# Four conditioned transformer layers with GQA, HGRN, MLA and FFN

A Trainium2 kernel in Tile, and a series of changes to it. Each change is traced through the code, then its result is given.

The kernel runs its own Python twice: a recording pass with `Fake` objects logs the order in which weights are wanted, and the building pass uses that log to prefetch them. Each logged weight row is loaded by DMA into a `raw` slot, split on ScalarE and VectorE into a high and a low float32r tile of tag `s`, and multiplied on TensorE into one of eight `ps` banks. Modulation vectors `mod` and gains `mA` are produced a little at a time by the generators `ada_first`, which `run` advances, and `ada_steps`, which the layer 0 `gqa` and `ffn` advance between their own steps. Normalised inputs `h` for the next sublayer are written by steps queued in `self.hooks`, which run between output tiles, between the matmul groups of `proj_f_first` and `proj_t_first`, or at a `flush`. All semaphores are generated from the order in which the code reads and writes tiles, and each tag has a fixed number of slots: 27 `s`, 14 `t`, 24 `m`, 6 `raw` and 8 `ps`.

## The inputs

The reference program's inputs, by name, type and shape:

~~~text
x: float32 [1, 256, 1024]
c: float32 [1, 1024]
ctx: float32 [1, 256, 1024]
c_ctx: float32 [1024]
w_ada: float32 [4, 1024, 6144]
b_ada: float32 [4, 6144]
norm_mix: float32 [4, 1024]
norm_ffn: float32 [4, 1024]
ffn_w_in: float32 [4, 1024, 6144]
ffn_conv_w: float32 [4, 3, 6144]
ffn_conv_b: float32 [4, 6144]
ffn_w_out: float32 [4, 3072, 1024]
gqa_w_in: float32 [2, 1024, 4096]
gqa_q_norm: float32 [2, 128]
gqa_k_norm: float32 [2, 128]
gqa_w_out: float32 [2, 2048, 1024]
hgrn_w_in: float32 [1, 1024, 5120]
hgrn_out_norm: float32 [1, 128]
hgrn_w_out: float32 [1, 1024, 1024]
hgrn_lower_bounds: float32 [4, 1024]
mla_w_in: float32 [1, 1024, 1056]
mla_q_norm: float32 [1, 768]
mla_kv_norm: float32 [1, 256]
mla_w_qb: float32 [1, 768, 1536]
mla_w_kvb: float32 [1, 256, 2048]
mla_w_out: float32 [1, 1024, 1024]
final_norm: float32 [1024]
~~~

## The kernel

This version passes the check below. Parts that the changes do not touch are left out, as marked.

~~~python
import concourse.bass as bass
import concourse.tile as tile
from concourse import mybir
F32 = mybir.dt.float32
F32R = mybir.dt.float32r
U8 = mybir.dt.uint8
AF = mybir.ActivationFunctionType
ALU = mybir.AluOpType
AX = mybir.AxisListType
PSUM = bass.MemoryType.PSUM
P = 128
D = 1024
SEQ = 256
T = 512
KD = D // P
DEPTH = 4
EPS = 1e-6
N_RAW = 6
LOOKAHEAD = 2
class Fake:
    def __getattr__(self, name):
        return self
    def __call__(self, *a, **k):
        return self
    def __getitem__(self, i):
        return self
    def __enter__(self):
        return self
    def __exit__(self, *a):
        return False
    def __iter__(self):
        return iter(())
    def __add__(self, o):
        return 0
    __radd__ = __add__
class Pair:
    def __init__(self, hi, lo):
        self.hi, self.lo = hi, lo
def view(t, off, dims):
    return bass.AP(tensor=t.tensor, offset=t.offset + off, ap=[list(t.ap[0])] + [list(d) for d in dims])
class Kernel:
# ... lines 42 to 55 left out
    def nm(self, base):
        self.names += 1
        return f"{base}_{self.phase}_{self.names}"
    def S(self, dt=F32R, what="s"):
        return self.spool.tile([P, 2, 512], dt, tag="s", name=self.nm(what))
    def pair(self, w=512, what="s"):
        if w == 512:
            t = self.S(what=what)
            return Pair(t[:, 0, :], t[:, 1, :])
        if self.half is None:
            t = self.S(what=what)
            self.half = Pair(t[:, 1, :w], t[:, 1, w:])
            return Pair(t[:, 0, :w], t[:, 0, w:])
        p, self.half = self.half, None
        return p
# ... lines 71 to 74 left out
    def flush(self):
        while self.hooks:
            self.hook()
    def TT(self, what="t"):
        return self.tpool.tile([P, 512], F32, tag="t", name=self.nm(what))
    def M(self, n=16):
        return self.mpool.tile([P, 16], F32, tag="m", name=self.nm("m"))
    def PS(self, what="ps"):
        return self.ppool.tile([P, 512], F32, tag="ps", name=self.nm(what))
# ... lines 84 to 92 left out
    def raw(self):
        return self.rpool.tile([P, 1024], F32, tag="raw", name=self.nm("raw"))
    def load(self):
        while self.n_dma < len(self.order) and self.raw_out < N_RAW - 2:
# ... lines 97 to 101 left out
            self.raw_out += 1
    def pump(self, ahead):
        self.load()
        while self.n_split < len(self.order) and len(self.splits) < ahead:
            i = self.n_split
            key, ap, n = self.order[i]
            t = self.raws.pop(i)
            hi = self.S(what="wh").rearrange("p a b -> p (a b)")
            lo = self.S(what="wl").rearrange("p a b -> p (a b)")
            self.nc.scalar.activation(hi[:, :n], t[:, :n], AF.Copy)
            self.nc.vector.tensor_tensor(out=lo[:, :n], in0=t[:, :n], in1=hi[:, :n].bitcast(F32), op=ALU.subtract)
            self.splits[i] = (hi, lo)
            self.raw_out -= 1
            self.n_split += 1
            self.load()
    def mm3(self, out, n, wh, wl, xh, xl):
        mm = self.nc.tensor.matmul
        for k in range(n):
            mm(out, wh(k), xh(k), start=(k == 0), stop=False)
            mm(out, wl(k), xh(k), start=False, stop=False)
            mm(out, wh(k), xl(k), start=False, stop=(k == n - 1))
    def split_from(self, pair, src, w=512, rows=P):
        hi, lo = pair.hi[:rows, :w], pair.lo[:rows, :w]
        self.nc.scalar.activation(hi, src, AF.Copy)
        self.nc.vector.tensor_tensor(out=lo, in0=src, in1=hi.bitcast(F32), op=ALU.subtract)
    def rstd_tokens(self, sums, nt, n):
# ... lines 128 to 130 left out
        return r
    def token_sums(self, sq, tiles):
        ps = self.PS("sums")
        for i, t in enumerate(tiles):
# ... lines 135 to 143 left out
    def setup(self):
        nc, io, cp = self.nc, self.io, self.cpool
        def const(name, shape, dt=F32):
            return cp.tile(shape, dt, name=name)
        self.ident = const("ident", [P, P])
        self.ones = const("ones", [P, P])
        self.mhalf = const("mhalf", [P, 16])
        self.sel = const("sel", [P, 8])
        self.cc = const("cc", [P, KD, 32])
        self.x = [const(f"x{k}", [P, T]) for k in range(KD)]
        self.cb = const("cb", [P, 2, D])
        self.bada = const("bada", [P, DEPTH, 48])
        self.gains = const("gains", [P, 2 * DEPTH + 1, KD])
        self.conv = const("conv", [P, DEPTH, 48, 4])
        self.mod = const("mod", [P, DEPTH, 6, KD, 2])
        self.mA = const("mA", [P, 2 * DEPTH, KD, 2])
        self.cosT = const("cosT", [P, SEQ])
        self.sinT = const("sinT", [P, SEQ])
        self.cosK = const("cosK", [P, 2, P])
        self.sinK = const("sinK", [P, 2, P])
        self.kg = [const(f"kg{j}", [P, P]) for j in range(2)]
        self.qg = const("qg", [P, 2])
        self.cosM = const("cosM", [P, SEQ])
        self.sinM = const("sinM", [P, SEQ])
        self.mg = const("mg", [P, 8])
        self.masks32 = const("masks32", [P, 5, 32], U8)
        self.mask6 = const("mask6", [P, P], U8)
        self.mask5 = const("mask5", [P, P])
        self.id32 = const("id32", [P, 32])
        self.og = const("og", [P, P])
        self.hlb = const("hlb", [P, 8, DEPTH])
        self.lb = const("lb", [P, 8, 2])
        nc.vector.memset(self.ones, 1.0)
        nc.vector.memset(self.mhalf, -0.5)
        nc.scalar.dma_start(out=self.cc, in_=io["cc"])
        nc.scalar.activation(self.cc, self.cc, AF.Silu)
        for k in range(KD):
            nc.scalar.dma_start(out=self.x[k], in_=io["x"][k])
        for t, n in ((self.sel, "sel"), (self.bada, "b_ada"), (self.gains, "gains"), (self.ident, "ident")):
            nc.scalar.dma_start(out=t, in_=io[n])
    def late_setup(self):
        nc, io = self.nc, self.io
        for j in range(2):
            nc.gpsimd.dma_start(out=self.cb[:, j, :], in_=io["cb"][j:j + 1, :].broadcast_to([P, D]))
        nc.scalar.activation(self.cb, self.cb, AF.Silu)
        for j in range(2):
            nc.gpsimd.dma_start(out=self.kg[j], in_=io["kg"][j:j + 1, :].broadcast_to([P, P]))
        for t, n in ((self.cosK, "cosK"), (self.sinK, "sinK"), (self.cosT, "cosT"), (self.sinT, "sinT"), (self.qg, "qg"), (self.conv, "conv"),
                     (self.hlb, "hlb"), (self.cosM, "cosM"), (self.sinM, "sinM"), (self.mg, "mg")):
            nc.gpsimd.dma_start(out=t, in_=io[n])
        nc.gpsimd.dma_start(out=self.og, in_=io["og"][0:1, :].broadcast_to([P, P]))
        nc.gpsimd.dma_start(out=self.id32, in_=io["id32"])
        nc.gpsimd.dma_start(out=self.mask5, in_=io["mask5"])
        m = self.TT()
        nc.gpsimd.dma_start(out=m[:, :160], in_=io["masks32"])
        nc.gpsimd.dma_start(out=m[:, 160:288], in_=io["mask6"])
        nc.gpsimd.tensor_copy(self.masks32.rearrange("p a b -> p (a b)"), m[:, :160])
        nc.gpsimd.tensor_copy(self.mask6, m[:, 160:288])
        self.lower_bounds()
    def lower_bounds(self):
        nc = self.nc
        h = self.hlb
        mx, e, sm = self.M(), self.TT(), self.M()
        ev = e[:, :8 * DEPTH].rearrange("p (a b) -> p a b", b=DEPTH) if not self.fake else e
        nc.vector.tensor_reduce(out=mx[:, :8], in_=h, axis=AX.X, op=ALU.max)
        bc = mx[:, :8].unsqueeze(2).broadcast_to([P, 8, DEPTH]) if not self.fake else mx
        nc.vector.tensor_tensor(out=ev, in0=h, in1=bc, op=ALU.subtract)
        nc.scalar.activation(ev, ev, AF.Exp)
        nc.vector.tensor_reduce(out=sm[:, :8], in_=ev, axis=AX.X, op=ALU.add)
        rc = self.M()
        nc.vector.reciprocal(rc[:, :8], sm[:, :8])
        bc = rc[:, :8].unsqueeze(2).broadcast_to([P, 8, DEPTH]) if not self.fake else rc
        nc.vector.tensor_tensor(out=ev, in0=ev, in1=bc, op=ALU.mult)
        cs = self.M()
# ... lines 218 to 220 left out
    def ada_load(self, i):
        if i < DEPTH * 6 * KD:
            self.ada_raw[i] = self.raw()
            self.nc.sync.dma_start(out=self.ada_raw[i], in_=self.io["w_ada"][i])
    def ada_first(self):
        nc = self.nc
        self.ada_raw = {}
        self.ada_load(0)
        self.ada_load(1)
        for blk in range(2):
            ps = self.PS("ada")
            for k in range(KD):
                i = blk * KD + k
                raw = self.ada_raw.pop(i)
                for g in range(4):
                    nc.tensor.matmul(ps[32 * g:32 * g + 32, :256], self.cc[:, k, :], raw[:, g * 256:(g + 1) * 256],
                                     start=(k == 0), stop=(k == KD - 1), tile_position=(0, 32 * g))
                self.ada_load(i + 2)
                if i == 8:
                    self.ada_end(0, 0, ev)
                yield
            ev = self.TT("ada")
            nc.scalar.activation(ev[:, :256], ps[:, :256], AF.Copy)
        self.ada_end(0, 1, ev)
    def ada_end(self, layer, blk, ev):
        nc = self.nc
        ps = self.PS("adaE")
        for j in range(2):
            nc.tensor.matmul(ps[:, j * 8:(j + 1) * 8], ev[:, j * P:(j + 1) * P], self.sel, start=True, stop=True)
        if self.fake:
            return
        out = self.mod[:, layer, blk].rearrange("p (g j) s -> p j g s", j=2)
        b = self.bada[:, layer, blk * 8:(blk + 1) * 8].rearrange("p (g j) -> p j g", j=2).unsqueeze(3).broadcast_to([P, 2, 4, 2])
        nc.vector.tensor_tensor(out=out, in0=ps[:, :16].rearrange("p (j g s) -> p j g s", j=2, g=4), in1=b, op=ALU.add)
        self.mod_gain(layer, blk)
    def mod_gain(self, layer, blk):
        if blk in (1, 4) and not self.fake:
            w = 2 * layer + (blk == 4)
            gn = self.gains[:, w, :].unsqueeze(2).broadcast_to([P, KD, 2])
            self.nc.vector.scalar_tensor_tensor(out=self.mA[:, w], in0=self.mod[:, layer, blk], scalar=1.0, in1=gn, op0=ALU.add, op1=ALU.mult)
    def ada_steps(self):
        nc = self.nc
        for i in range(2 * KD, DEPTH * 6 * KD):
            layer, blk, k = i // (6 * KD), i // KD % 6, i % KD
            if k == 0:
                acc = [self.M(), self.M()]
            raw = self.ada_raw.pop(i)
            for hf in range(2):
                c = slice(hf * 512, (hf + 1) * 512)
                for s in range(2):
                    nc.vector.scalar_tensor_tensor(out=self.TT("adaj") if s == 0 else raw[:, c], in0=raw[:, c], scalar=1.0, in1=self.cb[:, s, c],
                                                   op0=ALU.mult, op1=ALU.mult, accum_out=acc[hf][:, 2 * k + s:2 * k + s + 1])
                    if (hf, s) == (1, 1):
                        self.ada_load(i + 2)
                        if k == KD - 1:
                            self.ada_sum(layer, blk, acc)
                    yield
        while True:
            yield
    def ada_sum(self, layer, blk, acc):
        if self.fake:
            return
        nc = self.nc
        out = self.mod[:, layer, blk]
        a = [z.rearrange("p (k s) -> p k s", s=2) for z in acc]
        b = self.bada[:, layer, blk * 8:(blk + 1) * 8].unsqueeze(2).broadcast_to([P, KD, 2])
        nc.vector.tensor_tensor(out=out, in0=a[0], in1=a[1], op=ALU.add)
        nc.vector.tensor_tensor(out=out, in0=out, in1=b, op=ALU.add)
        self.mod_gain(layer, blk)
    def vec(self, layer, blk, k, s):
        return self.mod[:, layer, blk, k, s:s + 1]
    def ada(self, n=1):
        for _ in range(n):
            next(self.ada_it)
    def squares(self, k, s, S):
        nc = self.nc
        c = slice(s * SEQ, (s + 1) * SEQ)
        if k == 0:
            nc.scalar.activation(S[:, c], self.x[k][:, c], AF.Square)
        else:
            q = self.TT("sqt")
            nc.scalar.activation(q[:, c], self.x[k][:, c], AF.Square)
            nc.vector.tensor_tensor(out=S[:, c], in0=S[:, c], in1=q[:, c], op=ALU.add)
    def make_h(self, layer, ffn, s, S, h):
        nc = self.nc
        c0 = s * SEQ
        c = slice(c0, c0 + SEQ)
        w = 2 * layer + ffn
        box = []
        def stats():
            sums = self.token_sums(S, (2 * s, 2 * s + 1))
            box.append(self.rstd_tokens(sums[:, :2], 2, D))
        def rows():
            box.append(self.rows_of(box[0], 2))
        def tiles():
            rb = box[1]
            for k in range(KD):
                t = self.TT("ht")[:, :SEQ]
                a, b = self.mA[:, w, k, s:s + 1], self.vec(layer, 3 * ffn, k, s)
                hi, lo = h[k].hi[:, c], h[k].lo[:, c]
                nc.vector.scalar_tensor_tensor(out=t, in0=self.x[k][:, c], scalar=a, in1=rb[:, :SEQ], op0=ALU.mult, op1=ALU.mult)
                nc.scalar.activation(hi, t, AF.Identity, bias=b)
                nc.vector.scalar_tensor_tensor(out=lo, in0=t, scalar=b, in1=hi.bitcast(F32), op0=ALU.add, op1=ALU.subtract)
        return stats, rows, tiles
    def add_to_stream(self, layer, blk, m, ps, streams, S):
        nc = self.nc
        for s in streams:
            c = slice(s * SEQ, (s + 1) * SEQ)
            nc.vector.scalar_tensor_tensor(out=self.x[m][:, c], in0=ps[:, c], scalar=self.vec(layer, blk, m, s), in1=self.x[m][:, c],
                                           op0=ALU.mult, op1=ALU.add)
            if S is not None:
                self.squares(m, s, S)
    def out_tiles(self, layer, blk, tiles, ns, S=None, tail=0, after=None):
        n = len(tiles) - tail
        for m, get in tiles[:n]:
            f = get()
            ps = self.PS("out")
            f(ps[:, :ns * SEQ], 0, ns * SEQ)
            self.add_to_stream(layer, blk, m, ps, range(ns), S)
            self.hook()
        rest = [(m, get()) for m, get in tiles[n:]]
        for s in range(ns):
            for m, f in rest:
# ... lines 344 to 346 left out
                self.hook()
            if after:
                after(s)
    def weights_f(self, key, ap, x, nk=KD, step=P, off=0, got=None):
        hi, lo = got or self.want(key, ap, nk * step)
        w = lambda z: (lambda k: z[:, k * step + off:k * step + off + P])
        def f(out, c0, c1):
            self.mm3(out, nk, w(hi), w(lo), lambda k: x[k].hi[:, c0:c1], lambda k: x[k].lo[:, c0:c1])
        return f
    def proj_f(self, key, ap, x, w=T, nk=KD):
        f = self.weights_f(key, ap, x, nk)
        ps = self.PS("pf")
        f(ps[:, :w], 0, w)
        return ps
    def proj_f_first(self, items, x, ns):
        fs = [self.weights_f(key, ap, x) for key, ap in items]
        out = [self.PS("pf") for _ in items]
        for s in range(ns):
            if s or ns == 1:
                self.flush()
            for f, ps in zip(fs, out):
# ... lines 368 to 379 left out
    def proj_t(self, name, aps, x, out):
        n = len(aps)
        out += [self.PS("pt") for _ in range(4)]
        for i in range(n):
            hi, lo = self.want(name + (i,), aps[i], 1024)
            for t in range(4):
                self.mm_t(out[t], hi, lo, x, t, i, n)
                yield
    def proj_t_first(self, name, aps, x):
        n = len(aps)
# ... lines 390 to 393 left out
                self.flush()
            for i in range(n):
                for t in (2 * s, 2 * s + 1):
                    self.mm_t(out[t], *ws[i], x, t, i, n)
                    self.hook()
        return out
    def ffn_tile(self, layer, j, ps, ns):
        nc = self.nc
        u = self.TT("cvt")
        w = self.conv[:, layer, j]
        nc.scalar.activation(u[:, :ns * SEQ], ps[:, :ns * SEQ], AF.Identity, bias=w[:, 3:4], scale=w[:, 1:2])
        if self.fake:
            return u
        uv = u[:, :ns * SEQ].rearrange("p (s t) -> p s t", s=ns)
        pv = ps[:, :ns * SEQ].rearrange("p (s t) -> p s t", s=ns)
        nc.vector.scalar_tensor_tensor(out=uv[:, :, 1:], in0=pv[:, :, :SEQ - 1], scalar=w[:, 0:1], in1=uv[:, :, 1:], op0=ALU.mult, op1=ALU.add)
        nc.vector.scalar_tensor_tensor(out=uv[:, :, :SEQ - 1], in0=pv[:, :, 1:], scalar=w[:, 2:3], in1=uv[:, :, :SEQ - 1], op0=ALU.mult, op1=ALU.add)
        return u
    def ffn(self, layer, h, ns, after):
        nc = self.nc
        w = ns * SEQ
        S = None
        old = None
        io = self.io
        def item(f, side):
            return ("fi", layer, side, f), io["ffn_w_in"][layer * 48 + side * 24 + f]
        def out_tile(p, g, m):
            return m, lambda: self.weights_f(("fo", layer, p, m), io["ffn_w_out"][(layer * 3 + p) * KD + m], g)
        first = self.proj_f_first([item(f, side) for f in range(3) for side in range(2)][:5], h, ns)
        for p in range(3):
            g = []
            for j in range(KD):
                f = p * KD + j
                us = []
                for side in range(2):
                    ps = first[2 * f + side] if 2 * f + side < 5 else self.proj_f(*item(f, side), h, w)
                    us.append(self.ffn_tile(layer, side * 24 + f, ps, ns))
                    self.ada(4)
                a, v = us
                nc.scalar.activation(a[:, :w], a[:, :w], AF.Silu)
                nc.vector.tensor_tensor(out=v[:, :w], in0=a[:, :w], in1=v[:, :w], op=ALU.mult)
                gp = self.pair(w, "g")
                self.split_from(gp, v[:, :w], w)
                g.append(gp)
                if old is not None:
                    self.out_tiles(layer, 5, [out_tile(p - 1, old, j)], ns)
            old = g
        S = self.TT("S")
        self.out_tiles(layer, 5, [out_tile(2, old, m) for m in range(KD)], ns, S, tail=5 if ns > 1 else 0, after=lambda s: after(s, S, 1))
    def scores(self, q, kt, rows, r, streams):
        nc = self.nc
        mm = nc.tensor.matmul
        res = []
        def group(out, qt, c0, c1):
            qh, ql = q.hi[:rows, qt * P:(qt + 1) * P], q.lo[:rows, qt * P:(qt + 1) * P]
            mm(out, qh, kt.hi[:rows, c0:c1], start=True, stop=False)
            mm(out, ql, kt.hi[:rows, c0:c1], start=False, stop=False)
            mm(out, qh, kt.lo[:rows, c0:c1], start=False, stop=True)
        todo = []
        for qt in range(2):
            ps = self.PS("S")
            group(ps, qt, 0, T)
# ... lines 456 to 474 left out
        for p, (ps, parts) in zip(res, todo):
            for qt, a, b in parts:
                if streams > 1 or qt:
                    nc.vector.tensor_scalar(out=p[:, a:b], in0=p[:, a:b], scalar1=rc[:, qt:qt + 1], scalar2=None, op0=ALU.mult)
                else:
                    nc.scalar.activation(p[:, a:b], p[:, a:b], AF.Copy, scale=rc[:, qt:qt + 1])
# ... lines 481 to 513 left out
    def gqa_keys(self, j, pst):
# ... lines 515 to 522 left out
        for t in range(4):
            a = self.TT("gkt")
            if self.fake:
                kn.append(a)
                continue
            v4 = lambda z: z.rearrange("p (h d) -> p h d", h=4)
            nc.vector.tensor_tensor(out=v4(a), in0=v4(pst[t]), in1=r[:, t * 4:(t + 1) * 4].unsqueeze(2).broadcast_to([P, 4, P]), op=ALU.mult)
            if t < 2:
                c, s = self.kcos[:, t, :], self.ksin[:, t, :]
                u, o = self.TT("gkt"), self.TT("gkt")
                bc = lambda z, n: z.unsqueeze(1).broadcast_to([P, 4, n])
                nc.vector.tensor_tensor(out=v4(o), in0=v4(a), in1=bc(c, P), op=ALU.mult)
                nc.vector.tensor_tensor(out=v4(u)[:, :, 0:64], in0=v4(a)[:, :, 64:128], in1=bc(s[:, 0:64], 64), op=ALU.mult)
# ... lines 536 to 569 left out
    def query_rstd(self, sq, ns, n, scale):
        sums = self.token_sums(sq, range(2 * ns))
        r = self.rstd_tokens(sums[:, :2 * ns], 2 * ns, n)
        rs = self.M()
        self.nc.vector.tensor_scalar(out=rs[:, :2 * ns], in0=r[:, :2 * ns], scalar1=scale, scalar2=None, op0=ALU.mult)
        return rs
    def gqa_values(self, kvh, vt, pt, ns):
# ... lines 577 to 591 left out
    def gqa(self, layer, j, h, ns, after):
        nc = self.nc
        w = ns * SEQ
        W = self.io["gqa_w_in"]
        if not self.fake:
# ... lines 597 to 602 left out
            nc.vector.tensor_tensor(out=self.ksin[:, :, 64:128], in0=self.sinK[:, :, 64:128], in1=g[:, :, 0:64].broadcast_to([P, 2, 64]), op=ALU.mult)
        def keys_values(hf, mid=None):
            base = (j * 2 + hf) * 16
            name = ("gk", layer, hf)
            if hf:
                pk = []
                for _ in self.proj_t(name, [W[base + i] for i in range(4)], h, pk):
                    pass
            else:
                pk = self.proj_t_first(name, [W[base + i] for i in range(4)], h)
            kn = self.gqa_keys(j, pk)
            if mid:
                mid()
            pv = []
            for _ in self.proj_t(("gv", layer, hf), [W[base + 4 + i] for i in range(4)], h, pv):
                pass
            kt = self.gqa_keys_T(kn)
            vt = []
            for t in range(4):
                v = self.pair(512, "v")
                self.split_from(v, pv[t])
                vt.append(v)
            return kt, vt
        kv = {}
        qs, rs, soft, pts, ots = {}, {}, {}, {}, {}
        def query(i):
            hf = i // 8
            ps = self.proj_f(("gq", layer, i), W[(j * 2 + hf) * 16 + 8 + i % 8], h, w)
            qs[i] = self.gqa_query(j, ps, ns)
        def norm(i):
            rs[i] = self.query_rstd(qs[i][1], ns, P, P ** -0.5)
        def score(i):
            kt, vt = kv[i // 8]
            soft[i] = self.scores(qs[i][0], kt[(i % 8) // 2], P, rs[i], ns)
        def flip(i):
            pts[i] = self.transposed(soft.pop(i), True)
        def value(i):
            ots[i] = self.gqa_values((i % 8) // 2, kv[i // 8][1], pts.pop(i), ns)
        def out(qd, S=None, **kw):
            o = [ots.pop(4 * qd + n) for n in range(4)]
            got = {}
            def tile(m):
                def get():
                    c = m // 2
                    if c not in got:
                        got[c] = self.want(("go", layer, qd, c), self.io["gqa_w_out"][(j * 4 + qd) * 4 + c], 1024)
                    return self.weights_f(None, None, o, 4, SEQ, (m % 2) * P, got[c])
                return m, get
            tiles = [tile(m) for m in range(KD)]
            if kw:
                self.out_tiles(layer, 2, tiles, ns, S, **kw)
                return
            for t in tiles:
                self.out_tiles(layer, 2, [t], ns)
                yield
        def run(gen, n=99):
            for _ in range(n):
                next(gen, None)
        def step(i, kind):
            if 0 <= i < 16:
                kind(i)
        kv[0] = keys_values(0)
        for i in range(16):
            query(i)
            if layer == 0:
                self.ada(8)
            if i == 9:
                flip(6)
                value(6)
                flip(7)
                norm(9)
                kv[1] = keys_values(1, lambda: value(7))
                kv.pop(0)
                run(out(1))
                score(8)
                continue
            if i != 10:
                step(i - 3, flip)
            step(i - 1, score)
            norm(i)
            if i != 10:
                step(i - 3, value)
            if i == 7:
                run(out(0))
            if i == 11:
                pass
        score(15)
        o = out(2)
        for i in range(13, 16):
            run(o, 3)
            flip(i)
            if i == 15:
                run(o)
            value(i)
        S = self.TT("S")
        run(out(3, S, tail=KD if ns > 1 else 0, after=lambda s: after(s, S, 1 - s)))
    def mla(self, layer, h, after):
        nc = self.nc
        io = self.io
        H = 16
        Skv, Sq = self.TT("Skv"), self.TT("Sq")
        kvps = []
        first = self.proj_f_first([(("mkv", 0), io["mla_w_in"][6]), (("mkv", 1), io["mla_w_in"][7]), (("mkr",), io["mla_w_kr"][0]),
                                   (("mq", 0), io["mla_w_in"][0]), (("mq", 1), io["mla_w_in"][1])], h, 2)
        for m in range(2):
            ps = first[m]
            raw = self.TT("mlat")
            nc.scalar.activation(raw, ps, AF.Copy)
# ... lines 711 to 716 left out
            kvps.append(raw)
        psr = first[2]
        kr = self.TT("mlat")
        tr = self.TT("mlat")
# ... lines 721 to 724 left out
        NKB = 6
# ... lines 726 to 730 left out
        for m in range(6):
            ps = first[3 + m] if m < 2 else self.proj_f(("mq", m), io["mla_w_in"][m], h)
            if m == 0:
                nc.scalar.activation(Sq, ps, AF.Square)
# ... lines 735 to 757 left out
        def group(g):
            hi, lo = self.want(("mkvb", g), io["mla_w_kvb"][g], 1024)
            for pr in range(2):
                ps = self.PS("mla")
                self.weights_f(None, None, ckv, 2, 512, pr * P, (hi, lo))(ps, 0, T)
                for e in range(2):
                    i = 4 * g + 2 * pr + e
                    b = kbuf[i % NKB]
                    src = ps[e * 64:(e + 1) * 64, :]
                    self.split_from(b, src, rows=64)
                    keys[i] = b
            v = self.S(F32)
            for half in range(2):
                ps = self.PS("mla")
                for tt in range(2):
                    t = 2 * half + tt
                    c = slice(t * P, (t + 1) * P)
                    o = ps[:, tt * SEQ:(tt + 1) * SEQ]
                    self.mm3(o, 2, lambda k: ckv[k].hi[:, c], lambda k: ckv[k].lo[:, c],
                             lambda k: hi[:, k * 512 + 256:(k + 1) * 512], lambda k: lo[:, k * 512 + 256:(k + 1) * 512])
                nc.scalar.activation(v[:, half, :], ps, AF.Copy)
            vals[g] = v
        def query(i):
            ps = self.proj_f(("mqb", i), io["mla_w_qb"][i], cq, nk=6)
            a, t = self.TT("mlat"), self.TT("mlat")
            c = slice(0, SEQ)
            nc.scalar.activation(a[0:64, c], ps[0:64, c], AF.Copy)
            nc.scalar.activation(a[0:96, SEQ:], ps[0:96, SEQ:], AF.Copy)
            nc.vector.tensor_tensor(out=a[64:96, c], in0=ps[64:96, c], in1=self.cosM[64:96, :], op=ALU.mult)
            nc.vector.tensor_tensor(out=t[64:96, c], in0=ps[96:128, c], in1=self.sinM[96:128, :], op=ALU.mult)
            nc.vector.tensor_tensor(out=a[64:96, c], in0=a[64:96, c], in1=t[64:96, c], op=ALU.add)
            q = self.pair(512, "q")
            self.split_from(q, a[:96, :], rows=96)
            qs[i] = q
        def score(i):
            soft[i] = self.scores(qs.pop(i), keys[i], 96, rq, 2)
        def flip(i):
            pts[i] = self.transposed(soft.pop(i), False)
        def value(i):
            v = vals[i // 4]
            ps = self.PS("mla")
            for s in range(2):
                kbs = range(4) if s == 0 else (2, 3)
                for n, kb in enumerate(kbs):
                    for e in range(2):
                        src = pts[i + e][kb // 2] if s == 0 else pts[i + e][2]
                        hd = (i + e) % 4
                        nc.tensor.matmul(ps[64 * e:64 * e + 64, s * SEQ:(s + 1) * SEQ],
                                         v[:, kb // 2, (kb % 2) * SEQ + hd * 64:(kb % 2) * SEQ + (hd + 1) * 64],
                                         src[:, (kb % 2) * SEQ:(kb % 2 + 1) * SEQ],
                                         start=(n == 0), stop=(n == len(kbs) - 1), tile_position=(0, 64 * e))
            ot = self.pair(512, "oT")
            self.split_from(ot, ps)
            ots.append(ot)
            if not self.fake:
                pts.pop(i), pts.pop(i + 1)
        rq = self.query_rstd(Sq, 2, 768, 96.0 ** -0.5)
        def run(gen, n=99):
            for _ in range(n):
                next(gen, None)
# ... lines 818 to 833 left out
        S = self.TT("S")
        run(self.out_half(layer, "mo", io["mla_w_out"], ots, 1, S, tail=KD, after=lambda s: after(s, S, 1 - s)))
    def out_half(self, layer, name, arr, ys, hf, S=None, **kw):
        o = ys[4 * hf:4 * hf + 4]
        got = {}
# ... lines 839 to 852 left out
    def hgrn(self, layer, h, after):
        nc = self.nc
        mm = nc.tensor.matmul
        W = self.io["hgrn_w_in"]
# ... lines 857 to 865 left out
        def gating(b, pg):
# ... lines 867 to 873 left out
            gates[b] = g
        def block(b, first=False):
            base = b * 20
            if first:
                values(b, self.proj_t_first(("hv", b), [W[base + i] for i in range(4)], h))
            else:
                pv = []
                yield from self.proj_t(("hv", b), [W[base + i] for i in range(4)], h, pv)
                values(b, pv)
            pg = []
            yield from self.proj_t(("hg", b), [W[base + 4 + i] for i in range(4)], h, pg)
            gating(b, pg)
# ... lines 886 to 917 left out
        NLEV = 9
        def levels(i):
# ... lines 920 to 938 left out
            for lev in range(8):
                B = 1 << lev
# ... lines 941 to 945 left out
                if lev < 5:
                    ps = small(km, lambda o: (Q, o, [[2 * B, 16 // B], [512 + B, 2], [1, B]]))
                else:
                    ps = self.PS("sc")
                    for t in range(4):
                        c = slice(t * P, (t + 1) * P)
                        if lev < 7:
                            dims = [[2 * B, 64 // B], [512 + B, 2], [1, B]]
                            mm(ps[:, c], km[:, c], view(Q, t * P, dims), start=True, stop=True)
                        else:
                            o = t ^ 1
                            mm(ps[:, c], K[:, t % 2, c], Q[:, o % 2, o * P:(o + 1) * P], start=True, stop=True)
                np_ = 256 // B
                both = lambda z: view(z, 0, [[512 + B, 2], [2 * B, np_], [1, B]])
                nc.vector.tensor_tensor(out=both(K), in0=both(K), in1=view(prev, poff + 1, [[pstep - 1, 2], [2, np_], [0, B]]), op=ALU.mult)
                nc.vector.tensor_tensor(out=both(Q), in0=both(Q), in1=view(prev, pstep + poff + 1, [[-pstep - 1, 2], [2, np_], [0, B]]), op=ALU.mult)
                if lev < 7:
                    src = lambda a: view(prev, poff + a, [[pstep, 2], [2, np_]])
                    to, toff = (tot[0], 0) if lev == 0 else (tot[1], 512 - 4 * np_)
                    nc.vector.tensor_tensor(out=view(to, toff, [[np_, 2], [1, np_]]), in0=src(0), in1=src(1), op=ALU.mult)
# ... lines 966 to 978 left out
                else:
                    nc.scalar.activation(X, ps, AF.Copy)
                yield
            res[i] = (A, X, Q, K)
        ys = []
        def readout(i):
            if self.fake:
                for _ in range(3):
                    yield
                ys.append(Pair(Fake(), Fake()))
                return
            A, X, Q, K = res.pop(i)
            C = self.TT("C")
            ps = self.PS("sc")
            for t in range(2):
                o = ps[:, t * SEQ:(t + 1) * SEQ]
                c = slice(SEQ + t * P, SEQ + (t + 1) * P)
                mm(o, K[:, 0, c], Q[:, 1, :SEQ], start=True, stop=False)
                mm(o, K[:, 1, c], Q[:, 0, :SEQ], start=False, stop=True)
            nc.scalar.activation(C, ps, AF.Copy)
            yield
            V, G = vals[i // 4], gates[i // 4]
            hc = slice((i % 4) * P, (i % 4 + 1) * P)
            vt = lambda t: V[t // 2][:, t % 2, hc]
            ps = self.PS("ro")
            for t in range(4):
                c = slice(t * P, (t + 1) * P)
                parts = [(A[:, c], t), (X[:, (t ^ 1) * P:((t ^ 1) + 1) * P], t ^ 1)]
                if t < 2:
                    parts += [(C[:, s * SEQ + t * P:s * SEQ + (t + 1) * P], 2 + s) for s in range(2)]
                for n, (a, s) in enumerate(parts):
                    mm(ps[:, c], a, vt(s), start=(n == 0), stop=(n == len(parts) - 1))
            ss, y = self.M(), self.TT("y")
            for t in range(4):
                nc.scalar.activation(y[:, t * P:(t + 1) * P], ps[:, t * P:(t + 1) * P], AF.Square, accum_out=ss[:, t:t + 1])
            r = self.rstd_tokens(ss[:, :4], 4, P)
            for t in range(4):
                nc.vector.scalar_tensor_tensor(out=y[:, t * P:(t + 1) * P], in0=ps[:, t * P:(t + 1) * P], scalar=r[:, t:t + 1],
                                               in1=G[t // 2][:, t % 2, hc], op0=ALU.mult, op1=ALU.mult)
            yield
            ps = self.PS("yT")
            for t in range(4):
                nc.tensor.transpose(ps[:, t * P:(t + 1) * P], y[:, t * P:(t + 1) * P], self.ident)
            yt = self.pair(512, "yT")
            self.split_from(yt, ps)
            ys.append(yt)
            yield
        def out(hf, S=None, **kw):
            return self.out_half(layer, "ho", self.io["hgrn_w_out"], ys, hf, S, **kw)
        def fill(i):
            if i == 3:
                yield from block(1)
            if i < 7:
                yield from project(i + 1)
            else:
                yield from out(0)
        def run(gen, n=99):
            for _ in range(n):
                next(gen, None)
        run(block(0, True))
        run(project(0))
        for i in range(8):
            fl, ch = fill(i), levels(i)
            ro = readout(i - 1) if i else iter(())
            n = 4 if i == 3 else 1
            if i < 7:
                run(fl, 2 * n)
            run(ro, 1)
            for stage in range(NLEV):
                run(ch, 1)
                if stage in (2, 5):
                    run(ro, 1)
                if i < 7 or stage % 2:
                    run(fl, n)
            run(ch)
            run(ro)
            if i < 7:
                run(fl)
        ro = readout(7)
        for _ in range(3):
            run(ro, 1)
            run(fl, 1)
        run(fl)
        run(ro)
        S = self.TT("S")
        run(out(1, S, tail=KD, after=lambda s: after(s, S, 1 - s)))
    def run(self, out):
        nc = self.nc
        self.setup()
        first = self.ada_first()
        self.ada_it = self.ada_steps()
        S = self.TT("S")
        for s in range(2):
            for k in range(KD):
                self.squares(k, s, S)
        nxt = {"h": [self.pair(T, "h") for _ in range(KD)]}
        ready = [self.make_h(0, 0, s, S, nxt["h"]) for s in range(2)]
        for _ in range(8):
            next(first, None)
        for stats, rows, tiles in ready:
            stats()
            rows()
        for _ in first:
            pass
        ready[0][2]()
        self.hooks.append((ready[1][2],))
        self.late_setup()
        def after(layer, ffn, s, S, delay=0):
            if layer == DEPTH:
                nxt["S"] = S
                return
            ns = 1 if layer == DEPTH - 1 and ffn else 2
            if s >= ns:
                return
            if s == 0:
                nxt["h"] = [self.pair(ns * SEQ, "h") for _ in range(KD)]
            stats, rows, tiles = self.make_h(layer, ffn, s, S, nxt["h"])
            self.hooks += [()] * delay + [(stats,), (rows, tiles)]
        for layer in range(DEPTH):
            last = layer == DEPTH - 1
            for ffn in range(2):
                self.phase = f"L{layer}{'f' if ffn else 'm'}"
                h = nxt.pop("h")
                then = lambda s, S, delay=0, layer=layer, ffn=ffn: after(layer + ffn, 1 - ffn, s, S, delay)
                if ffn:
                    self.ffn(layer, h, 1 if last else 2, then)
                elif layer % 3 == 0:
                    self.gqa(layer, layer // 3, h, 1 if last else 2, then)
                elif layer % 3 == 1:
                    self.hgrn(layer, h, then)
                else:
                    self.mla(layer, h, then)
                h = None
        S = nxt["S"]
        sums = self.token_sums(S, (0, 1))
        r = self.rstd_tokens(sums[:, :2], 2, D)
        rb = self.rows_of(r, 2)
        for k in range(KD):
            t = self.TT()
            nc.vector.scalar_tensor_tensor(out=t[:, :SEQ], in0=self.x[k][:, :SEQ], scalar=self.gains[:, 2 * DEPTH, k:k + 1], in1=rb[:, :SEQ],
                                           op0=ALU.mult, op1=ALU.mult)
            (nc.sync if k % 2 else nc.scalar).dma_start(out=out[k], in_=t[:, :SEQ])
MANUAL = False
N_S, N_T, N_M = 27, 14, 24
def tile_kernel(tc, io, out):
    import contextlib
    nc = tc.nc
    fake = Fake()
    rec = Kernel(fake, fake, [fake] * 6, io, None)
    rec.run(out)
    with contextlib.ExitStack() as st:
        pool = lambda n, b, **k: st.enter_context(tc.tile_pool(name=n, bufs=b, **k))
        pools = [pool("const", 1), pool("slots", N_S), pool("tmp", N_T), pool("small", N_M), pool("raw", N_RAW), pool("psum", 8, space=PSUM)]
        if MANUAL:
            st.enter_context(tc.manual_schedule())
        k = Kernel(tc, nc, pools, io, rec.log)
        k.run(out)
def layouts(inputs):
    import numpy as np
    a = {k: np.asarray(v) for k, v in inputs.items()}
    f32 = np.float32
    c = np.ascontiguousarray
    def feat(w):
        K, M = w.shape
        return c(w.reshape(K // P, P, M // P, P).transpose(2, 1, 0, 3).reshape(M // P, P, K))
    def tok(w, n=512, kk=2):
        K = w.shape[0]
        return c(w.reshape(K // (P * kk), kk, P, n).transpose(0, 2, 1, 3).reshape(-1, P, kk * n))
# ... lines 1147 to 1156 left out
    io["cb"] = c(np.stack([a["c"][0], a["c_ctx"]]))
    io["b_ada"] = c(a["b_ada"].reshape(DEPTH, 48, P).transpose(2, 0, 1))
    gl = []
    for i in range(DEPTH):
        gl += [a["norm_mix"][i], a["norm_ffn"][i]]
    gl.append(a["final_norm"])
    io["gains"] = c(np.stack(gl).reshape(-1, KD, P).transpose(2, 0, 1))
    cv = np.concatenate([a["ffn_conv_w"], a["ffn_conv_b"][:, None, :]], axis=1)
    io["conv"] = c(cv.reshape(DEPTH, 4, 48, P).transpose(3, 0, 2, 1))
    io["ffn_w_in"] = np.concatenate([feat(w) for w in a["ffn_w_in"]])
    io["ffn_w_out"] = np.concatenate([feat(w[p * D:(p + 1) * D]) for w in a["ffn_w_out"] for p in range(3)])
# ... lines 1168 to 1190 left out
    io["og"] = c(a["hgrn_out_norm"])
    io["hlb"] = c(a["hgrn_lower_bounds"].reshape(DEPTH, 8, P).transpose(2, 1, 0))
    w = a["mla_w_in"][0]
    io["mla_w_in"] = feat(w[:, :1024])
# ... lines 1195 to 1210 left out
    io["sel"] = sel
    rows = SEQ // 64
    def tables(rot):
        row = np.repeat(np.arange(rows, dtype=f32), 64)
        col = np.tile(np.arange(64, dtype=f32), rows)
        ax = rot // 2
        inv = np.power(f32(10000.0), -np.arange(0, ax, 2, dtype=f32) / f32(ax)).astype(f32)
        ang = np.concatenate([row[:, None] * inv, col[:, None] * inv], axis=-1)
        return np.cos(ang).astype(f32), np.sin(ang).astype(f32)
    cos, sin = tables(P)
# ... lines 1221 to 1230 left out
    io["masks32"] = c(np.stack([np.tile(level(l)[:32, :32], (4, 1)) for l in range(5)], axis=1).astype(f32).reshape(P, 160))
    io["mask5"], io["mask6"] = level(5).astype(f32), level(6).astype(f32)
    io["id32"] = np.tile(np.eye(32, dtype=f32), (4, 1))
    return io
def kernel(**inputs):
# ... lines 1236 to 1242 left out
    io = {n: nc.dram_tensor(f"in_{n}", v.shape, _mybir.dt.from_np(v.dtype), kind="ExternalInput").ap() for n, v in arrays.items()}
    out = nc.dram_tensor("out_0_dram", (KD, P, SEQ), F32, kind="ExternalOutput").ap()
# ... lines 1245 to 1250 left out
~~~

## The check

Each version is built for the chip and then run in the instruction-level simulator with its race detector on. The run must end, and the outputs must be finite and agree with the reference within bounds. A version can fail by a data race (a PSUM bank conflict among them), a semaphore race, a deadlock, NaN or inf, wrong values, a read of memory that it has not written, or a refusal by the build. The simulator fills memory that was never written with NaN and refuses most reads of bytes that still belong to an earlier tile. Tile gives a tile its slot at its first write; tiles of one tag take their slots in the order in which the code first writes them, while other ready work may be reordered; a deadlock over slots is found when the kernel is built.

## Change 1, to the kernel above

~~~diff
--- before.py
+++ after.py
@@ -275,8 +275,6 @@
                         if k == KD - 1:
                             self.ada_sum(layer, blk, acc)
                     yield
-        while True:
-            yield
     def ada_sum(self, layer, blk, acc):
         if self.fake:
             return
@@ -289,9 +287,10 @@
         self.mod_gain(layer, blk)
     def vec(self, layer, blk, k, s):
         return self.mod[:, layer, blk, k, s:s + 1]
-    def ada(self, n=1):
-        for _ in range(n):
+    def ada_to(self, n):
+        while self.ada_n < n:
             next(self.ada_it)
+            self.ada_n += 1
     def squares(self, k, s, S):
         nc = self.nc
         c = slice(s * SEQ, (s + 1) * SEQ)
@@ -415,6 +414,7 @@
         S = None
         old = None
         io = self.io
+        a0, a1 = self.ada_n, 128 + 192 * (layer + 1)
         def item(f, side):
             return ("fi", layer, side, f), io["ffn_w_in"][layer * 48 + side * 24 + f]
         def out_tile(p, g, m):
@@ -428,7 +428,8 @@
                 for side in range(2):
                     ps = first[2 * f + side] if 2 * f + side < 5 else self.proj_f(*item(f, side), h, w)
                     us.append(self.ffn_tile(layer, side * 24 + f, ps, ns))
-                    self.ada(4)
+                    if layer < DEPTH - 1:
+                        self.ada_to(a0 + (a1 - a0) * (2 * f + side + 1) // 48)
                 a, v = us
                 nc.scalar.activation(a[:, :w], a[:, :w], AF.Silu)
                 nc.vector.tensor_tensor(out=v[:, :w], in0=a[:, :w], in1=v[:, :w], op=ALU.mult)
@@ -661,11 +662,15 @@
         def step(i, kind):
             if 0 <= i < 16:
                 kind(i)
+        def fill(i):
+            if layer == 0:
+                done[0] += 1
+                self.ada_to(min(96, 96 * done[0] // 44))
+        done = [0]
         kv[0] = keys_values(0)
         for i in range(16):
             query(i)
-            if layer == 0:
-                self.ada(8)
+            fill(i)
             if i == 9:
                 flip(6)
                 value(6)
@@ -678,8 +683,10 @@
                 continue
             if i != 10:
                 step(i - 3, flip)
+                fill(i)
             step(i - 1, score)
             norm(i)
+            fill(i)
             if i != 10:
                 step(i - 3, value)
             if i == 7:
@@ -1067,6 +1074,7 @@
         self.setup()
         first = self.ada_first()
         self.ada_it = self.ada_steps()
+        self.ada_n = 0
         S = self.TT("S")
         for s in range(2):
             for k in range(KD):
~~~

The change replaces `ada(n)` with `ada_to(n)`, which advances the now finite `ada_steps` generator to counted targets spread over the layer 0 `gqa` stages and each `ffn` but the last. Two things are to be checked: whether every block of `mod` and `mA` is complete by the target reached before `add_to_stream` or `make_h` reads it, and whether `ada_to` never calls `next` on an exhausted `ada_it`.

`ada_steps` yields four times for each `i` from 16 to 191, so a block of `mod` takes 32 steps, with `ada_sum` in the last. Blocks 2 to 5 of layer 0 end at steps 32, 64, 96 and 128; layers 1, 2 and 3 end at 320, 512 and 704. In layer 0 `gqa`, 24 `fill` calls precede `run(out(0))`, and `96 * 24 // 44` is 52, past block 2. There are 16 + 14 + 15 = 45 calls in all, so 96 is reached and `mA[:, 1]` is written before `make_h` serves the `ffn`. There block 5 is first read at `f` = 8, after the target 96 + 224 * 18 // 48 = 180. Each `ffn` of layers 0 to 2 reaches its `a1` (320, 512, 704) before its last `out_tiles` queues the next `make_h`.

The generator has 176 * 4 = 704 yields. `ada_to` calls `next` only while `self.ada_n < n`, and the largest `n` is 704, in layer 2. `if layer < DEPTH - 1` keeps layer 3 out. The 704th `next` returns at the last `yield`, and there is no 705th.

Verdict: it passes the check.

Result: the version passed the check.

## Change 2, on top of change 1

This one passes the check and is taken as given; a later change starts from it.

~~~diff
--- before.py
+++ after.py
@@ -1068,7 +1068,7 @@
         run(fl)
         run(ro)
         S = self.TT("S")
-        run(out(1, S, tail=KD, after=lambda s: after(s, S, 1 - s)))
+        run(out(1, S, tail=KD, after=lambda s: after(s, S, 1 + MD * s - s)))
     def run(self, out):
         nc = self.nc
         self.setup()
@@ -1081,14 +1081,10 @@
                 self.squares(k, s, S)
         nxt = {"h": [self.pair(T, "h") for _ in range(KD)]}
         ready = [self.make_h(0, 0, s, S, nxt["h"]) for s in range(2)]
-        for _ in range(8):
-            next(first, None)
-        for stats, rows, tiles in ready:
-            stats()
-            rows()
-        for _ in first:
-            pass
-        ready[0][2]()
+        for n, step in ((4, ready[0][0]), (2, ready[0][1]), (0, ready[1][0]), (2, ready[1][1]), (99, lambda: self.pump(3)), (0, ready[0][2])):
+            for _ in range(n):
+                next(first, None)
+            step()
         self.hooks.append((ready[1][2],))
         self.late_setup()
         def after(layer, ffn, s, S, delay=0):
@@ -1101,7 +1097,7 @@
             if s == 0:
                 nxt["h"] = [self.pair(ns * SEQ, "h") for _ in range(KD)]
             stats, rows, tiles = self.make_h(layer, ffn, s, S, nxt["h"])
-            self.hooks += [()] * delay + [(stats,), (rows, tiles)]
+            self.hooks += [()] * delay + [(stats,)] + [()] * (G0 if s == 0 else G1) + [(rows, tiles)]
         for layer in range(DEPTH):
             last = layer == DEPTH - 1
             for ffn in range(2):
@@ -1127,7 +1123,8 @@
                                            op0=ALU.mult, op1=ALU.mult)
             (nc.sync if k % 2 else nc.scalar).dma_start(out=out[k], in_=t[:, :SEQ])
 MANUAL = False
-N_S, N_T, N_M = 27, 14, 24
+NF, MD, A0, G0, G1, FT, FD0, FD1 = 5, 1, 8, 0, 0, 5, 0, 1
+N_S, N_T, N_M, N_RAW = 27, 14, 24, 6
 def tile_kernel(tc, io, out):
     import contextlib
     nc = tc.nc
~~~

## Change 3, to the kernel above

~~~diff
--- before.py
+++ after.py
@@ -1037,27 +1037,30 @@
                 next(gen, None)
         run(block(0, True))
         run(project(0))
+        more = block(1)
         for i in range(8):
             fl, ch = fill(i), levels(i)
             ro = readout(i - 1) if i else iter(())
-            n = 4 if i == 3 else 1
             if i < 7:
-                run(fl, 2 * n)
+                run(fl, 2)
             run(ro, 1)
             for stage in range(NLEV):
                 run(ch, 1)
-                if stage in (2, 5):
+                if stage in (2, 4, 6):
                     run(ro, 1)
-                if i < 7 or stage % 2:
-                    run(fl, n)
+                run(fl, 1)
+                if 1 <= i <= 4 and stage < 8:
+                    run(more, 1)
+            if i == 4:
+                run(more)
             run(ch)
             run(ro)
             if i < 7:
                 run(fl)
         ro = readout(7)
-        for _ in range(3):
+        for _ in range(4):
             run(ro, 1)
-            run(fl, 1)
+            run(fl, 2)
         run(fl)
         run(ro)
         S = self.TT("S")
~~~

The change advances a `block(1)` generator named `more` through iterations 1 to 4 of the `hgrn` loop and respaces the `fill` and `readout` steps. Two things are to be checked: whether `vals[1]` and `gates[1]` are set before `readout(4)` reads them, and whether the `ps` banks and `s` slots suffice for everything that `more`, `fill(3)`, `levels` and `readout` hold together.

`fill(3)` still begins with `yield from block(1)`, so two generators compute block 1. `run(fl)` ends one at `i` = 3 and `run(more)` the other at `i` = 4, while `readout(4)` starts at `i` = 5. `vals[1]` and `gates[1]` are set by then.

`proj_t` yields 16 times; its four `pt` banks are written one per step and read only afterwards, by `values` or `gating`. `more` takes 16 steps at `i` = 1 and 2, so at stage 0 of `i` = 3 it opens "hg" and by stage 3 fills four banks. `fill(3)` opened its own "hv" with `run(fl, 2)` and holds four more. At stage 4 all 8 `ps` slots are taken, and the bank `ps` that `small` returns gets none.

A `pt` bank returns only after four weights, and neither projection has all four. In stage 4 the bank `yT` follows the one of `small`, `yt` needs `yT`, and the next `wh` and `wl` follow `yt` in tag `s`. Four unsplit weights and two `ada_raw` rows therefore keep all six `raw` slots, and the next load waits too. The circle is closed.

Verdict: it deadlocks.

Result: the version deadlocked.

~~~text
DeadlockException: Deadlock detected!
Tile raw_L1m_1769_9504 (needed by I-9505, InstDMACopy from kernel.py::99) is waiting for a slot of tag 'raw' of pool 'raw' (bufs=6); all of that tag's slots are held by raw_L0f_1424_7191, raw_L0f_1432_7234, raw_L1m_1717_9173, raw_L1m_1731_9249, raw_L1m_1746_9311, raw_L1m_1760_9412.
Tile sc_L1m_1764_9465 (needed by I-9466, InstMatmult from kernel.py::931) is waiting for a slot of tag 'ps' of pool 'psum' (bufs=8); all of that tag's slots are held by pt_L1m_1725_9241, pt_L1m_1726_9242, pt_L1m_1727_9243, pt_L1m_1728_9244, pt_L1m_1740_9303, pt_L1m_1741_9304, pt_L1m_1742_9305, pt_L1m_1743_9306.
If the tiles on a line above must be live at the same time, raise bufs= for their tag or give some of them another tag.
  line 1248, in kernel: with _tile.TileContext(nc) as tc:
~~~

## Change 4, on top of change 2

~~~diff
--- before.py
+++ after.py
@@ -275,6 +275,8 @@
                         if k == KD - 1:
                             self.ada_sum(layer, blk, acc)
                     yield
+        while True:
+            yield
     def ada_sum(self, layer, blk, acc):
         if self.fake:
             return
@@ -287,10 +289,9 @@
         self.mod_gain(layer, blk)
     def vec(self, layer, blk, k, s):
         return self.mod[:, layer, blk, k, s:s + 1]
-    def ada_to(self, n):
-        while self.ada_n < n:
+    def ada(self, n=1):
+        for _ in range(n):
             next(self.ada_it)
-            self.ada_n += 1
     def squares(self, k, s, S):
         nc = self.nc
         c = slice(s * SEQ, (s + 1) * SEQ)
@@ -414,7 +415,6 @@
         S = None
         old = None
         io = self.io
-        a0, a1 = self.ada_n, 128 + 192 * (layer + 1)
         def item(f, side):
             return ("fi", layer, side, f), io["ffn_w_in"][layer * 48 + side * 24 + f]
         def out_tile(p, g, m):
@@ -428,8 +428,7 @@
                 for side in range(2):
                     ps = first[2 * f + side] if 2 * f + side < 5 else self.proj_f(*item(f, side), h, w)
                     us.append(self.ffn_tile(layer, side * 24 + f, ps, ns))
-                    if layer < DEPTH - 1:
-                        self.ada_to(a0 + (a1 - a0) * (2 * f + side + 1) // 48)
+                    self.ada(4)
                 a, v = us
                 nc.scalar.activation(a[:, :w], a[:, :w], AF.Silu)
                 nc.vector.tensor_tensor(out=v[:, :w], in0=a[:, :w], in1=v[:, :w], op=ALU.mult)
@@ -662,15 +661,11 @@
         def step(i, kind):
             if 0 <= i < 16:
                 kind(i)
-        def fill(i):
-            if layer == 0:
-                done[0] += 1
-                self.ada_to(min(96, 96 * done[0] // 44))
-        done = [0]
         kv[0] = keys_values(0)
         for i in range(16):
             query(i)
-            fill(i)
+            if layer == 0:
+                self.ada(8)
             if i == 9:
                 flip(6)
                 value(6)
@@ -683,10 +678,8 @@
                 continue
             if i != 10:
                 step(i - 3, flip)
-                fill(i)
             step(i - 1, score)
             norm(i)
-            fill(i)
             if i != 10:
                 step(i - 3, value)
             if i == 7:
~~~

The change puts back `ada(n)` with its fixed counts and the endless tail of `ada_steps`, and leaves the reordered opening and hook delays in place. Two things are to be checked: whether the counts of 8 per `gqa` query and 4 per `ffn_tile` fill each block of `mod` before its reader, and whether the early `pump(3)` still fits the `s` and `raw` slots.

A block of `mod` takes 32 advances of `ada_steps`: eight values of `i`, four yields each, with `ada_sum` in the last. Layer 0 `gqa` calls `self.ada(8)` after each of 16 queries. At `i` = 7 that makes 64 before `run(out(0))`, and block 2 needs 32. After the sixteenth it is 128, which completes blocks 3, 4 and 5 and `mA[:, 1]` before the `ffn` or its `make_h` reads them. Each `ffn` adds 48 * 4 = 192 before its last `out_tiles`: 320, 512 and 704, each the end of the next layer's sixth block. Layer 3's advances fall into `while True`, so `next` always returns.

`pump(3)` follows 99 advances, which exhaust `ada_first`; only `ada_raw[16]` and `ada_raw[17]` remain. `load` stops at `raw_out < N_RAW - 2`, four weights, so six `raw` slots suffice. Three splits take 6 `s` tiles and the eight `h` pairs written next take 8, which is 14 of 27. The first `self.ada` call follows `query(0)`, so the restored counts change nothing held there.

Verdict: it passes the check.

Result: the version passed the check.

## Change 5, to the kernel above

~~~diff
--- before.py
+++ after.py
@@ -428,7 +428,7 @@
                 for side in range(2):
                     ps = first[2 * f + side] if 2 * f + side < 5 else self.proj_f(*item(f, side), h, w)
                     us.append(self.ffn_tile(layer, side * 24 + f, ps, ns))
-                    self.ada(4)
+                    self.ada(5 if layer == 0 else 4)
                 a, v = us
                 nc.scalar.activation(a[:, :w], a[:, :w], AF.Silu)
                 nc.vector.tensor_tensor(out=v[:, :w], in0=a[:, :w], in1=v[:, :w], op=ALU.mult)
@@ -661,11 +661,13 @@
         def step(i, kind):
             if 0 <= i < 16:
                 kind(i)
+        def fill(i):
+            if layer == 0:
+                self.ada(2)
         kv[0] = keys_values(0)
         for i in range(16):
             query(i)
-            if layer == 0:
-                self.ada(8)
+            fill(i)
             if i == 9:
                 flip(6)
                 value(6)
@@ -678,8 +680,10 @@
                 continue
             if i != 10:
                 step(i - 3, flip)
+                fill(i)
             step(i - 1, score)
             norm(i)
+            fill(i)
             if i != 10:
                 step(i - 3, value)
             if i == 7:
~~~

The change splits the layer 0 `gqa` call of `ada(8)` into calls of `ada(2)` through `fill`, up to three per iteration, and raises the layer 0 `ffn` count to 5. Two things are to be checked: whether block 2 of `mod` is written before `out(0)` reads it, and whether blocks 3 and 4 and `mA[:, 1]` are written before `make_h` reads them for the layer 0 `ffn`.

Each block of `mod` takes 32 advances of `ada_steps`, and the 32nd runs `ada_sum`. In each of the iterations 0 to 7 `fill` is called three times, so 24 calls of `self.ada(2)` give 48 advances before `run(out(0))`. Block 2 needs 32 and is written.

Over the whole loop `fill` is called 16 times after `query(i)`, 14 times inside `if i != 10:` and 15 times after `norm(i)`, because `i == 9` leaves by `continue`. That is 45 calls and 90 advances. Block 3 ends at 64, but block 4 ends at 96, and only then does `mod_gain(0, 4)` write `mA[:, 1]`.

No `ada` call follows until the `ffn` loop, whose first one comes after `proj_f_first`. Before it, `out(3, ...)` has queued `make_h`, and the `flush` in `proj_f_first` leaves no hook waiting. Its `tiles` passes `self.mA[:, w, k, s:s + 1]` with `w` = 1 as `scalar`. That column has no earlier writer in the code, so the read meets unwritten SBUF.

Verdict: it reads memory that it has not written, or goes out of bounds.

Result: the version read memory that it had not written, or went out of bounds.

~~~text
RuntimeError: Attempt to read data for sbuf tensor mA_91 (id: 24) accessed memory that's uninitialized
~~~
